# A change to a kernel

A Trainium2 kernel in Tile. Each change is traced through the code before it is run; then its result is given, and at the end why.

## The inputs

From the reference program:

~~~python
D_MODEL = 1024
BATCH = 1
SEQ = 128
DEPTH = 2
DEC_BATCH = 1
DEC_SEQ = 256
PAST_LEN = 128
GRID_W = 64
Q_BLOCK = 128
ROPE_BASE = 10000.0
EPS = 1e-6
N_BRANCH = 4
BRANCH_DIM = 256
RWKV_HEADS = 4
RWKV_HEAD_DIM = 64
RWKV_DIM = RWKV_HEADS * RWKV_HEAD_DIM
RWKV_DECAY_RANK = 64
RWKV_ICLR_RANK = 64
RWKV_GATE_RANK = 128
RWKV_GN_EPS = 64e-5
MLA_HEADS = 4
MLA_NOPE = 64
MLA_ROPE = 32
MLA_VDIM = 64
MLA_Q_RANK = 256
MLA_KV_RANK = 128
GQA_HEADS = 4
GQA_KV_HEADS = 2
GQA_HEAD_DIM = 64
NA_HEADS = 4
NA_HEAD_DIM = 64
NA_DIM = NA_HEADS * NA_HEAD_DIM
NA_WIN_H = 8
NA_WIN_W = 16
FFN_DIM = ((8 * D_MODEL + 3 * 256 - 1) // (3 * 256)) * 256
IN_WIDTHS = (RWKV_DIM, RWKV_DIM, RWKV_DIM, 2 * RWKV_DECAY_RANK, 2 * RWKV_ICLR_RANK, RWKV_GATE_RANK,
             MLA_Q_RANK, MLA_KV_RANK, MLA_ROPE,
             GQA_HEADS * GQA_HEAD_DIM, GQA_KV_HEADS * GQA_HEAD_DIM, GQA_KV_HEADS * GQA_HEAD_DIM,
             NA_DIM, NA_DIM, NA_DIM,
             N_BRANCH * D_MODEL)
~~~

The reference program's inputs, by name, type and shape:

~~~text
x_prompt: float32 [1, 128, 1024]
x_sample: float32 [1, 256, 1024]
c: float32 [1, 1024]
state_rwkv: float32 [1, 2, 2, 4, 64, 64]
cache_mla_ckv: float32 [1, 2, 128, 128]
cache_mla_kpe: float32 [1, 2, 128, 32]
cache_gqa_k: float32 [1, 2, 128, 2, 64]
cache_gqa_v: float32 [1, 2, 128, 2, 64]
cache_na_k: float32 [1, 2, 128, 4, 64]
cache_na_v: float32 [1, 2, 128, 4, 64]
c_ctx: float32 [1024]
w_mod: float32 [2, 1024, 6144]
b_mod: float32 [2, 6144]
norm_mix_pre: float32 [2, 1024]
norm_mix_post: float32 [2, 1024]
norm_ffn_pre: float32 [2, 1024]
norm_ffn_post: float32 [2, 1024]
w_in: float32 [2, 1024, 6944]
rwkv_w0: float32 [2, 2, 256]
rwkv_w2: float32 [2, 2, 64, 256]
rwkv_a0: float32 [2, 2, 256]
rwkv_a2: float32 [2, 2, 64, 256]
rwkv_g2: float32 [2, 128, 256]
rwkv_k_k: float32 [2, 256]
rwkv_k_a: float32 [2, 256]
rwkv_r_k: float32 [2, 4, 64]
rwkv_ln_g: float32 [2, 256]
rwkv_ln_b: float32 [2, 256]
mla_q_norm: float32 [2, 256]
mla_w_uq: float32 [2, 256, 384]
mla_kv_norm: float32 [2, 128]
mla_w_ukv: float32 [2, 128, 512]
gqa_q_norm: float32 [2, 64]
gqa_k_norm: float32 [2, 64]
na_rel_bias: float32 [2, 4, 15, 31]
w_branch: float32 [2, 4, 256, 1024]
w_out: float32 [2, 1024, 1024]
ffn_w_gate: float32 [2, 1024, 2816]
ffn_w_up: float32 [2, 1024, 2816]
ffn_w_down: float32 [2, 2816, 1024]
~~~

## The kernel

This version passes the check below. Parts that the changes do not touch are left out, as marked.

~~~python
import math
from contextlib import ExitStack
import numpy as np
import concourse.bass as bass
import concourse.tile as tile
from concourse import mybir
F32 = mybir.dt.float32
F32R = mybir.dt.float32r
I32 = mybir.dt.int32
AF = mybir.ActivationFunctionType
OP = mybir.AluOpType
AX = mybir.AxisListType
PSUM = bass.MemoryType.PSUM
# ... lines 14 to 17 left out
NP = 128
NL = 256
NT = NP + NL
FM = 22
SPANS = ((0, NP), (NP, NT))
GROUP_COLS = ((0, 128, 0), (128, 384, 1))
BR_D, BR_C, BR_B, BR_A = 3, 2, 1, 0
KORD = (0, 4, 1, 5, 2, 6, 3, 7)
# ... lines 26 to 31 stand in the diff
POOL_FFN = (3, 2)
WARM0 = 14
WARM1, WARM2, WARM3 = 3, 6, 3
WARM = (3, 6, 4, 4, 4, 6)
QV = (1, 1)
QUICK, LO_G, HI_V = 1, (5, 7), (2, 3, 4, 5, 6, 7)
# ... lines 38 to 42 left out
VMOD_IN = (range(0, 24), range(24, 32))
YORD = (0, 1, 2, 3, 5, 4, 6, 7)
Z_ORDER = ("vb", "k0", "r0", "va", "k1", "r1", "gq0", "gq1", "gk", "glo")
def _cols():
    r = np.arange
    z = {
        "wlo": r(768, 896), "alo": r(896, 1024), "glo": r(1024, 1152),
        "k0": r(256, 384), "k1": r(384, 512), "r0": r(0, 128), "r1": r(128, 256),
# ... lines 51 to 64 left out
    per = max(1, 1024 // width)
    return [(k, min(per, nk - k)) for k in range(0, nk, per)]
def layer_plan(l):
# ... lines 68 to 79 left out
    tiles = [(b, m) for b in GATE_ORDER for m in range(8)]
# ... lines 81 to 96 left out
    for m in range(3, FM):
        gemm("gate", m, KD, 128)
        gemm("up", m, KD, 128)
# ... lines 100 to 106 left out
def mod_unit(w, l, sg, part, k, width=256):
# ... lines 108 to 110 left out
    return a.reshape(128, 4, 512)[:, :, part * width:(part + 1) * width].reshape(128, 4 * width)
def unit_data(w, u):
# ... lines 113 to 115 left out
    elif kind == "wide_z":
        a = w["w_in"][l][k * 128:(k + 1) * 128, np.concatenate([COLS[c] for c in WIDE_Z])]
    elif kind == "wide_f":
        rows = slice(k * 128, (k + 1) * 128)
        a = np.concatenate([w["ffn_w_" + n][l][rows, m * 128:(m + 1) * 128] for n, m in WIDE_F], 1)
    elif kind == "mod":
        a = mod_unit(w, l, *what, k)
    elif kind == "br":
        b, h = what
        a = w["w_branch"][l, b]
        if b == BR_C:
            a = a.reshape(4, 64, D)[[0, 2, 1, 3]].reshape(256, D)
        a = a[:, h * 256:(h + 1) * 256].reshape(2, 128, 2, 128).transpose(1, 2, 0, 3)
    else:
        src = {"out": "w_out", "gate": "ffn_w_gate", "up": "ffn_w_up", "down": "ffn_w_down"}[kind]
        a = _tile_rows(w[src][l], k, n)[:, :, what * 128:(what + 1) * 128]
# ... lines 132 to 140 stand in the diff
    i0[:, C_IDENT:C_IDENT + 128] = np.eye(128)
    t = np.arange(NL)
    pos = np.stack([t // 64, t % 64], -1).astype(np.float32)
    def tables(rot):
        nf = rot // 4
        inv = 10000.0 ** (-np.arange(nf, dtype=np.float32) / nf)
        ang = (pos[:, :, None] * inv.astype(np.float32)).reshape(NL, rot // 2).astype(np.float32)
        return np.cos(ang).astype(np.float32), np.sin(ang).astype(np.float32)
    c[:, C_FLIP:C_FLIP + 128] = np.eye(128)[::-1]
    cg, sg = tables(64)
    p = np.arange(128)
# ... lines 152 to 157 left out
            c[i - 32, C_PERM + i] = 1.0
    cm, sm = tables(32)
    c[64:80, C_ROPEM:C_ROPEM + NL] = cm.T
    c[80:96, C_ROPEM:C_ROPEM + NL] = cm.T
    c[96:112, C_ROPEM:C_ROPEM + NL] = -sm.T
# ... lines 163 to 173 stand in the diff
    i0[:64, C_ONES + 3] = 1.0
    i0[64:, C_ONES + 4] = 1.0
    i0[:64, C_ONES + 5] = 1.0 / 64
    i0[64:, C_ONES + 6] = 1.0 / 64
    return i0, c
def bias_windows(rel):
    p, qb, i, c = np.ogrid[:128, :2, :4, :64]
    row = qb * 2 + 1 - p // 64
    q = 63 - p % 64
    c0 = np.clip(q - 8, 0, 48)
    inside = (c >= c0) & (c < c0 + 16) & (i >= 0) & (row >= 0)
# ... lines 185 to 199 left out
def host_arrays(w):
# ... lines 201 to 248 left out
    return {
        "w": np.concatenate([unit_data(w, u).reshape(-1) for u in whole_plan()]),
        "wm0": np.stack([np.concatenate([mod_unit(w, 0, 0, i // 4, i % 4 * 2 + j, 128) for j in range(2)], 1)
# ... lines 252 to 258 left out
        "bt": bias_windows(w["na_rel_bias"]),
# ... lines 260 to 266 left out
def build(tc, I, O):
# ... lines 268 to 270 left out
    PP = ent(tc.tile_pool(name="keep", bufs=1))
    PS = ent(tc.tile_pool(name="psum", bufs=1, space=PSUM))
    PD = ent(tc.tile_pool(name="dram", bufs=1, space=DRAM))
    V, S, G, T = nc.vector, nc.scalar, nc.gpsimd, nc.tensor
    def dma(out, in_):
        return nc.sync.dma_start(out, in_)
    def dap(t, off, ap):
        return bass.AP(tensor=t.tensor, offset=t.offset + off, ap=ap)
    def bank(tag, bufs, name="bank"):
# ... lines 280 to 289 left out
    def bk_rw(which=None):
        if which is None:
            flip[0] ^= 1
            which = "AB"[flip[0]]
        return bank("rw" + which, 1)
    cst = PP.tile([128, NCONST], F32, name="cst")
    cst0 = PP.tile([128, NCONST0], F32, name="cst0")
    ident = cst0[:, C_IDENT:C_IDENT + 128]
# ... lines 298 to 301 left out
    RB, HB = 3, 4
# ... lines 303 to 319 left out
        per = max(1, 512 // width)
# ... lines 321 to 330 left out
    def split_to(n, eng=None):
        while hst["split"] < min(n, len(HALVES)):
# ... lines 333 to 335 left out
            sl = slice(c, c + w)
            hi = PP.tile([128, 512], F32R, name="whi", tag="whi", bufs=HB)
            lo = PP.tile([128, 512], F32R, name="wlo_", tag="wlo_", bufs=HB)
# ... lines 339 to 361 left out
    PAR = {}
# ... lines 363 to 375 left out
    def load_rest(l, part=None, queue=nc.sync):
        p, dma = PAR[l], queue.dma_start
        if part in (None, 0) and l == 0:
# ... lines 379 to 388 left out
        V.scalar_tensor_tensor(y, t, 5.0, y, op0=OP.add, op1=OP.mult)
        V.tensor_mul(t, y, y)
        V.scalar_tensor_tensor(t, t, -0.5 * 0.375 ** 3, x, op0=OP.mult, op1=OP.mult)
        return V.scalar_tensor_tensor(y, t, 0.5625, y, op0=OP.add, op1=OP.mult)
    def small_tile(n, key, bufs=6):
        t = PP.tile([128, 32], F32, name="tiny", tag="tiny_" + key, bufs=bufs)
        return t[:, :n]
    def rstd_of(ps, n, eps, key="m"):
        x, y, t = small_tile(n, key), small_tile(n, key + "y", 2), small_tile(n, key)
        V.tensor_scalar(x, ps, eps, None, op0=OP.add)
# ... lines 399 to 413 left out
    def mod_mm(ps, raw, part, k, width=256):
# ... lines 415 to 436 left out
    def mod_copy(l, sg, part, width=256):
# ... lines 438 to 440 left out
    def mod_place(l, sg, part, mt, ps, width=256):
# ... lines 442 to 446 left out
        sl = slice(part * nt, (part + 1) * nt)
# ... lines 448 to 455 left out
    def scales(l, which, part=None, a=None):
        v, m, o = PAR[l]["vec"], MOD[l], which * 24
        if a is None:
            a = PP.tile([128, 8, 2], F32, name="A", tag="A", bufs=2)
        sl = slice(0, 8) if part is None else slice(part, 8, 4)
# ... lines 461 to 473 left out
    def sq_tile():
        return PP.tile([128, NT], F32, name="sq", tag="sq", bufs=2)
# ... lines 476 to 481 left out
    def high_low(u, a, b, k, quick, lo, hi=True, key=1, order=None):
        h = PP.tile([128, 2, NT], F32R, name="hk", tag="hk", bufs=8)
        for g, (c0, c1) in enumerate(SPANS):
# ... lines 485 to 490 left out
            last_hi[:] = [S.activation(h[:, 0, c0:c1] if quick else u[:, c0:c1], u[:, c0:c1], AF.Identity,
                                       scale=a[:, k, g:g + 1], bias=b[:, k, g:g + 1])]
# ... lines 493 to 501 left out
        ps, ps3 = ps
# ... lines 503 to 535 left out
    def post_norm(x, mg, ps):
        r = rstd_of(ps[:, 0:3], 3, 1e-6)
        rb = bk_rw()
        bcast_rows(rb, r)
        for m in YORD:
            V.tensor_mul(mg[m], mg[m], rb[:, :NT])
            (G if m < 5 else V).tensor_add(x[:, m, :], x[:, m, :], mg[m])
            (dma if m < 5 else nc.scalar.dma_start)(O["y"][:, m, :], x[:, m, :])
    def gemm(key, xs, evac, n=NT, bk=bk_mm):
        ps = bk()
        nk = len(xs)
        k = 0
        while k < nk:
# ... lines 549 to 551 left out
            while left:
                (hi, lo), (_, _, cols, _) = take_half(u)
                hn = cols // 128
                for j in range(hn):
                    wh, wl = hi[:, j * 128:(j + 1) * 128], lo[:, j * 128:(j + 1) * 128]
# ... lines 557 to 565 left out
    def wide(key, i, k, h):
# ... lines 567 to 571 left out
        for half in range(2):
            hi, lo = take_half(u)[0]
            for j in range(3):
                o = wide_ps[half * 3 + j][:, :NT]
                wh, wl = hi[:, j * 128:(j + 1) * 128], lo[:, j * 128:(j + 1) * 128]
# ... lines 577 to 579 left out
    def gemm_tok(key, xs, width, evac):
        ps = [bk_mm(), bk_mm(), bk_md()]
        k = 0
        while k < KD:
            u = next_unit(key)
            left = PLAN[u][4]
            while left:
                (hi, lo), (_, _, cols, _) = take_half(u)
                hn = cols // width
                for j in range(hn):
                    wh, wl = hi[:, j * width:(j + 1) * width], lo[:, j * width:(j + 1) * width]
# ... lines 591 to 638 left out
    def mixer(l, x, xspill, hs, M, merged_of):
        p = PAR[l]
        hz = [hs[k] for k in range(KD)]
        vec, small, cache, half, ka1 = p["vec"], p["small"], p["cache"], p["half"], p["ka1"]
        ready = set()
        Z = {}
# ... lines 645 to 651 stand in the diff
                 "nq0": "z4", "nq1": "z5", "nk0": "z6", "nk1": "z7", "gq0": "z8", "gq1": "z9", "gk": "z10",
                 "cq0": "z4", "cq1": "z6"}
        def z_evac(name):
            def f(ps):
                if name == "ckv":
                    Z[name] = M.tile([128, 512], F32, name="ck")
                    dma(Z[name][:, NT:], I["ckv"][l])
                    S.activation(Z[name][:, :NT], ps[:, :NT], AF.Copy)
# ... lines 660 to 663 left out
                elif name == "glo":
                    S.activation(Z[name], ps[:, :NT], AF.Tanh, scale=0.5)
                    V.tensor_scalar(Z[name], Z[name], 0.5, 0.5, op0=OP.mult, op1=OP.add)
                elif name in ("nq0", "nq1"):
                    S.activation(Z[name][:, 0:NP], ps[:, 0:NP], AF.Copy)
                    S.activation(rev(Z[name][:, NP:NT]), blocks(ps[:, NP:NT]), AF.Copy)
                else:
                    S.activation(Z[name], ps[:, :NT], AF.Copy)
# ... lines 672 to 676 left out
        def va_evac(ps):
            for t in range(3):
                S.activation(vA[:, t, :], ps[t][:, :288], AF.Copy)
            dma(vd[0].rearrange("(t p) v -> p t v", p=128), vA[:, :, 0:256])
            dma(O["kpe_o"][l], vA[:, 0, 256:288])
            Z["va"] = vA
        def vb_evac(ps):
            for t in range(3):
                S.activation(vB[:, t, :], ps[t][:, :384], AF.Copy)
            dma(O["gv_o"][l], vB[:, 0, 0:128])
            dma(O["nv_o"][l], vB[:, 0, 128:384])
            Z["vb"] = vB
        def gate_evac(b, m):
            def f(ps):
                gates[b, m] = M.tile([128, NT], F32, name="gate", tag="gate", bufs=LAG + 2)
                S.activation(gates[b, m], ps[:, :NT], AF.Tanh, scale=0.5)
            return f
        mref = []
        def main():
# ... lines 696 to 704 left out
            for i in range(len(tiles) + LAG):
# ... lines 706 to 716 left out
                if i >= LAG and (i - LAG) % 2:
                    b, m1 = tiles[i - LAG]
                    yield lambda: b in ready
                    if merged is None:
                        merged = merged_of()
                        mref.append(merged)
                    hi, lo = take_half(next_unit(("br", l, (b, m1 // 2))))[0]
                    for m in (m1 - 1, m1):
                        ps = bk_mm()
                        for k in range(2):
                            o = (m % 2) * 256 + k * 128
                            xh, xl = brs[b, k][:, 0, :], brs[b, k][:, 1, :]
                            T.matmul(ps[:, :NT], hi[:, o:o + 128], xh, start=(k == 0), stop=False)
                            T.matmul(ps[:, :NT], hi[:, o:o + 128], xl, start=False, stop=False)
                            T.matmul(ps[:, :NT], lo[:, o:o + 128], xh, start=False, stop=(k == 1))
                            yield
                        gt = gates.pop((b, m))
                        if b == GATE_ORDER[0]:
                            V.scalar_tensor_tensor(merged[:, m, :], gt, 1.0, ps[:, :NT], op0=OP.add, op1=OP.mult)
                        else:
                            V.scalar_tensor_tensor(gt, gt, 1.0, ps[:, :NT], op0=OP.add, op1=OP.mult)
# ... lines 738 to 744 left out
        def hi_lo(dst, ps):
            S.activation(dst[:, 0, :], ps, AF.Copy)
            V.tensor_sub(dst[:, 1, :], ps, dst[:, 0, :].bitcast(F32))
        def softmax_rows(sc, n, scale, src):
            e = M.tile([128, NT], F32, name="prob", tag="prob", bufs=2)
            mx, nb, sm, rc = (small_tile(1, "a") for _ in range(4))
            V.reduce_max(mx, src, axis=AX.X)
            V.tensor_scalar(nb, mx, -scale, None, op0=OP.mult)
            S.activation(e[:, :n], src, AF.Exp, bias=nb, scale=scale, accum_out=sm)
            V.reciprocal(rc, sm)
            V.tensor_scalar(e[:, :n], e[:, :n], rc, None, op0=OP.mult)
            return e
        def attention(b, scale, prep, q_of, k_of, v_of, bias_of=None):
            for pr in range(2):
# ... lines 759 to 761 left out
                def scores(qb):
                    ps = [bk_at(), bk_at()]
                    parts = []
                    for par in range(2):
                        own, ctx = k_of(pr, par)
                        if qb < 0:
                            parts.append([(0, 128, own[:, 0:128])])
                        elif ctx is None:
                            parts.append([(0, 384, own[:, 128:512])])
# ... lines 771 to 777 left out
                def soft(unit, ps):
# ... lines 779 to 783 left out
                    bt = bias_of(pr, par)
# ... lines 785 to 824 left out
                dst = out_tile(b, pr)
# ... lines 826 to 841 left out
        def attention_d():
            yield from wait_z("nq0", "nk0")
            bts = {}
            def prep(pr):
                yield from wait_z(f"nq{pr}", f"nk{pr}")
                dma(O["nk_o"][l][pr], Z[f"nk{pr}"][:, 0:128])
                for par in range(2):
                    h = pr * 2 + par
                    bt = M.tile([128, 2, 256], F32, name="bt", tag="kh", bufs=2)
# ... lines 851 to 883 left out
        def attention_c():
# ... lines 885 to 887 left out
            for nm in ("gk", "gq0", "gq1"):
# ... lines 889 to 891 left out
                t = sq_tile()
                V.tensor_mul(t[:, :NL], pb[:, 0:NL], cst[:, C_SING:C_SING + NL])
                V.tensor_mul(z, z, cst[:, C_COSG:C_COSG + NL])
# ... lines 895 to 900 left out
            def k_of(pr, par):
                s = slice(par * 64, par * 64 + 64)
                return Z["gk"][s, :], cache[s, K_GK:K_GK + 128]
            def v_of(pr, par, j):
                if j == 3:
                    return cache[:, K_GV + par * 64:K_GV + par * 64 + 64]
                return vB[:, j, par * 64:par * 64 + 64]
            yield from attention(BR_C, 64 ** -0.5, prep, q_of, k_of, v_of)
        def attention_b():
            yield from wait_z("va")
            kr = M.tile([128, 3, 32], F32, name="kr")
            t1 = M.tile([128, 4, 2, 16], F32, name="kt")
            cos = cst[:, C_KPE:C_KPE + 32].rearrange("p (t f) -> p t f", t=2)
            sin = cst[:, C_KPE + 32:C_KPE + 64].rearrange("p (t f) -> p t f", t=2)
            x1, x2 = vA[:, 1:3, 256:272], vA[:, 1:3, 272:288]
            V.tensor_copy(kr[:, 0, :], vA[:, 0, 256:288])
            V.tensor_mul(t1[:, 0], x1, cos)
            V.tensor_mul(t1[:, 1], x2, sin)
            V.tensor_mul(t1[:, 2], x1, sin)
            V.tensor_mul(t1[:, 3], x2, cos)
            V.tensor_sub(kr[:, 1:3, 0:16], t1[:, 0], t1[:, 1])
            V.tensor_add(kr[:, 1:3, 16:32], t1[:, 2], t1[:, 3])
# ... lines 923 to 926 left out
            for t in range(3):
                T.matmul(pk[64:96, t * 128:(t + 1) * 128], kr[:, t, :], ident, start=True, stop=True)
            kp = M.tile([128, 512], F32, name="kp")
            dma(kp[64:96, NT:], I["kpe"][l])
            S.activation(kp[64:96, 0:NT], pk[64:96, 0:NT], AF.Copy)
            yield 1
            ps = bk_at()
            for i, nm in enumerate(("cq0", "cq1")):
                sq = sq_tile()
                S.activation(sq, Z[nm], AF.Square)
                for t in range(3):
                    T.matmul(ps[:, t:t + 1], sq[:, t * 128:(t + 1) * 128], ones(1), start=(i == 0 and t == 0),
                             stop=(i == 1 and t == 2), skip_group_check=True)
                yield 2
            sq = sq_tile()
# ... lines 942 to 948 left out
            for i in range(2):
                z = Z[f"cq{i}"]
                V.scalar_tensor_tensor(z, z, vec[:, V_QN + i:V_QN + i + 1], pb[:, :NT], op0=OP.mult, op1=OP.mult)
            pb = bk_at()
            bcast_rows(pb, r[:, 3:6])
            V.scalar_tensor_tensor(ck[:, :NT], ck[:, :NT], vec[:, V_KVN:V_KVN + 1], pb[:, :NT],
                                   op0=OP.mult, op1=OP.mult)
            dma(O["ckv_o"][l], ck[:, 0:128])
            yield 3
            vm = M.tile([128, 4, 256], F32, name="vm", tag="v4")
            for j in range(4):
                pv_ = bk_at()
                T.matmul(pv_[:, 0:256], ck[:, j * 128:(j + 1) * 128], small[:, S_UV:S_UV + 256], start=True, stop=True)
                S.activation(vm[:, j, :], pv_[:, 0:256], AF.Copy)
                yield 1
            qh, kh = {}, {}
            def prep(pr):
                for par in range(2):
# ... lines 967 to 972 left out
                    S.activation(q[0:64, :], pq[0:64, :NT], AF.Copy)
                    S.activation(q[64:96, 0:NP], pq[64:96, 0:NP], AF.Copy)
                    t = sq_tile()
                    V.tensor_mul(q[64:96, NP:NT], pq[64:96, NP:NT], cst[64:96, C_ROPEM:C_ROPEM + NL])
                    V.tensor_mul(t[64:96, 0:NL], pq[96:128, NP:NT], cst[96:128, C_ROPEM:C_ROPEM + NL])
                    V.tensor_add(q[64:96, NP:NT], q[64:96, NP:NT], t[64:96, 0:NL])
# ... lines 979 to 982 left out
                for par in range(2):
                    kt = M.tile([128, 512], F32, name="kh", tag="kh", bufs=2)
                    S.activation(kt[0:64, :], pk2[par * 64:par * 64 + 64, :], AF.Copy)
# ... lines 986 to 996 left out
        def side_rwkv():
# ... lines 998 to 1001 left out
            for pr in range(2):
                pt_ = bk_rw()
                for t in range(3):
                    T.transpose(pt_[:, t * 128:(t + 1) * 128], Z[f"r{pr}"][:, t * 128:(t + 1) * 128], ident)
                hi_lo(out_tile(BR_A, pr), pt_[:, :NT])
                yield 2
            ready.add(BR_A)
        CDEC = -0.5 * math.exp(-0.5)
# ... lines 1010 to 1030 stand in the diff
            for d in range(2):
                ps = bk_rw()
                T.matmul(ps[:, :NT], small[d * 64:d * 64 + 64, S_W2 + pr * 128:S_W2 + (pr + 1) * 128],
                         Z["wlo"][d * 64:d * 64 + 64, :], start=True, stop=True)
                S.activation(lw[:, d, 1:385], ps[:, :NT], AF.Tanh, scale=0.5, bias=half[:, d * 2 + pr:d * 2 + pr + 1])
                yield 2
            V.tensor_scalar(lw[:, :, 1:385], lw[:, :, 1:385], CDEC, CDEC, op0=OP.mult, op1=OP.add)
            kk = M.tile([128, NT], F32, name="kk", tag="kk")
            V.tensor_scalar(kk, Z[f"k{pr}"], vec[:, V_KK + pr:V_KK + pr + 1], None, op0=OP.mult)
            sq = sq_tile()
            S.activation(sq, kk, AF.Square)
            ps = bk_rw()
# ... lines 1043 to 1046 left out
            cx = e4([128, 2, NT], "cx")
            mask = cst[:, C_SCAN:C_SCAN + NT]
            V.tensor_tensor_scan(cx[:, 0, :], lw[:, 0, 0:384], mask, 0.0, op0=OP.add, op1=OP.mult)
            V.tensor_tensor_scan(cx[:, 1, ::-1], lw[:, 1, 385:1:-1], mask, 0.0, op0=OP.add, op1=OP.mult)
            yield 2
            ps = bk_rw()
            bcast_pairs(ps, r)
            V.tensor_mul(kk, kk, ps[:, :NT])
            lwv = lw[:, :, 1:385]
            V.tensor_add(lwv, lwv, cx)
            ei = e4([128, 2, NT], "ei")
            S.activation(ei, lwv, AF.Exp, scale=-1.0)
# ... lines 1059 to 1094 stand in the diff
                ps = bk_rw()
                T.matmul(ps[:, :NT], small[d * 64:d * 64 + 64, S_A2 + pr * 128:S_A2 + (pr + 1) * 128],
                         Z["alo"][d * 64:d * 64 + 64, :], start=True, stop=True)
                S.activation(a[:, d, :], ps[:, :NT], AF.Tanh, scale=0.5,
                             bias=half[:, 4 + d * 2 + pr:4 + d * 2 + pr + 1])
                yield 1
            V.tensor_scalar(a, a, 0.5, 0.5, op0=OP.mult, op1=OP.add)
            kd = e4([128, 2, NT], "kd")
            G.tensor_scalar(kd, a, vec[:, V_KA + pr:V_KA + pr + 1], ka1[:, pr:pr + 1], op0=OP.mult, op1=OP.add)
            kz = Z[f"k{pr}"]
# ... lines 1105 to 1152 stand in the diff
                for t in range(3):
                    ps = bk_rw()
                    T.matmul(ps[:, 0:256], cst[:, C_FLIP:C_FLIP + 128], vA[:, 2 - t, 0:256], start=True, stop=True)
# ... lines 1156 to 1251 stand in the diff
            yb = e4([128, 3, 128], "yb")
            vv = e4([128, 3, 128], "vv")
            dma(yf, yd[0].rearrange("(t p) v -> p t v", p=128))
            dma(yb, yd[1].rearrange("(t p) v -> p t v", p=128))
            dma(vv, vd[0].rearrange("(t p) v -> p t v", p=128)[:, :, pr * 128:(pr + 1) * 128])
            yield 8
            pbn = bk_rw()
# ... lines 1259 to 1265 left out
            def b6(a):
                return a[:, :, None].to_broadcast([128, 6, 64])
            y6 = v6(yf)
            pyb = bk_rw()
            for t in range(3):
                T.matmul(pyb[:, t * 128:(t + 1) * 128], cst[:, C_FLIP:C_FLIP + 128], yb[:, 2 - t, :],
# ... lines 1272 to 1275 left out
            V.tensor_scalar(s1, s1, 1.0 / 64, None, op0=OP.mult)
# ... lines 1277 to 1281 left out
            V.tensor_scalar(s2, s2, 1.0 / 64, 64e-5, op0=OP.mult, op1=OP.add)
# ... lines 1283 to 1286 left out
            V.tensor_mul(yf, yf, lng[:, None, :].to_broadcast([128, 3, 128]))
            V.tensor_add(yf, yf, lnb[:, None, :].to_broadcast([128, 3, 128]))
# ... lines 1289 to 1291 left out
            pg = bk_rw()
# ... lines 1293 to 1295 left out
            V.tensor_mul(rr, yf.rearrange("p t v -> p (t v)"), pg[:, :NT])
# ... lines 1297 to 1300 left out
        for k in range(KD):
            h = PP.tile([128, 2, NT], F32R, name="hk", tag="hk", bufs=8)
            S.activation(h[:, 0, :], merged[:, k, :], AF.Copy, scale=0.5)
            V.scalar_tensor_tensor(h[:, 1, :], merged[:, k, :], 0.5, h[:, 0, :].bitcast(F32),
                                   op0=OP.mult, op1=OP.subtract)
# ... lines 1306 to 1310 left out
    def out_gemm(kind, l, xs, q, x, work, ztag, acc_tags, tags, stats=True):
        ps2, ps3 = bk_rw(), bk_o()
# ... lines 1313 to 1316 left out
        def tmp():
# ... lines 1318 to 1321 left out
        def evac(m):
            def f(ps):
                new = [tmp() for _ in range(3 if stats else 1)]
                S.activation(new[0], ps[:, :NT], AF.Square)
                t = work.tile([128, NT], F32, name=f"mg{m}", tag=f"{ztag}{m}")
                for g, (c0, c1) in enumerate(SPANS):
                    end[:] = [V.tensor_scalar(t[:, c0:c1], ps[:, c0:c1], q[:, m, g:g + 1], None, op0=OP.mult)]
# ... lines 1329 to 1363 left out
    def start(x, M):
        for h in range(4):
            dma(x[:, 2 * h:2 * h + 2, :], I["x"][:, 2 * h:2 * h + 2, :])
            if h == 0:
                dma(cst0, I["const0"])
# ... lines 1369 to 1377 stand in the diff
        load_params(0)
        load_quarter(1)
        fetch(nc.sync)
        ps = bk_rw("B")
        mod_ps[0, 0] = bk_rw("A")
        def mod_quarter(q, ks):
            for k in ks:
                mod_mm(mod_ps[0, 0], wm[q * 4 + k // 2][:, k % 2, :], q, k, 128)
# ... lines 1386 to 1399 left out
        S.activation(cth, cs, AF.Tanh, scale=0.5)
        V.scalar_tensor_tensor(cs, cth, 1.0, cs, op0=OP.add, op1=OP.mult)
        V.tensor_scalar(cs, cs, 0.5, None, op0=OP.mult)
# ... lines 1403 to 1412 left out
        pb = bk_rw("B")
# ... lines 1414 to 1419 left out
        a, first = scales(0, 0, 0)
        rb = M.tile([128, NT], F32, name="rb", tag="z1")
        S.activation(rb, pb[:, :NT], AF.Copy)
        hs = {}
        def wide_start(q):
            for j, k in enumerate((q, 4 + q)):
                wide(("wide_z", 0, None), 2 * q + j, k, hs[k])
                for part, step in enumerate(REST):
                    if step == 2 * q + j:
                        with tc.issue_after(last_split[0].ins):
                            load_rest(0, part, nc.scalar)
        for k in (0, 4):
            V.tensor_mul(x[:, k, :], x[:, k, :], pb[:, :NT])
        with tc.issue_after(first.ins):
            split_to(SPN)
            for q in range(4):
                if q:
                    mod_quarter(q, range(KD))
                    mod_place(0, 0, q, mod_copy(0, 0, q, 128), bk_rw("B"), 128)
# ... lines 1439 to 1457 left out
        for g in range(2):
            dma(csd[g].rearrange("(p k) -> p k", k=KD), csc[:, g * KD:(g + 1) * KD])
        return hs, sx
    x = PP.tile([128, KD, NT], F32, name="xm", tag="xm")
    for l in range(L):
        with tc.tile_pool(name=f"mix{l}", bufs=1) as M:
            if l == 0:
                hs, sx = start(x, M)
                xd = I["x"]
            else:
                xd = PD.tile([128, KD, NT], F32, name="xd", tag="xd", bufs=2)
                dma(xd, x)
# ... lines 1470 to 1475 left out
            dma(x, xd)
            mg, ps = out_gemm("out", l, ms, post_scale(l, 0), x, M, "z", ("zw", "za", "zg"), ("z8", "z9", "z10"))
            hs, sx = bridge(x, mg, ps, sx, scales(l, 1), shift(l, 1), ("wide_f", l, None))
        with tc.tile_pool(name=f"ffn{l}", bufs=1) as M:
# ... lines 1480 to 1484 left out
            dma(cb, bass.AP(tensor=csd.tensor, offset=csd.offset, ap=[[0, 128], [D, 2], [1, D]]))
            acc = M.tile([128, len(VMOD), 2], F32, name="acc")
            todo = list(VMOD_IN[l])
            def add_bias(t):
                (ml, m0), t0 = VMOD[t - 7], t - 7
                b = PAR[ml]["vec"][:, V_BMOD + m0:V_BMOD + m0 + 8, None]
                V.tensor_add(mod_tile(ml)[:, m0:m0 + 8, :], acc[:, t0:t + 1, :], b.to_broadcast([128, 8, 2]))
# ... lines 1492 to 1539 left out
def kernel(**inputs):
# ... lines 1541 to 1545 left out
    I = {k[3:]: nc.dram_tensor(k, a.shape, mybir.dt.from_np(a.dtype), kind="ExternalInput").ap()
# ... lines 1547 to 1562 left out
~~~

## The check

Each version is built for the chip and then run in the instruction-level simulator with its race detector on. The run must end, and the outputs must be finite and agree with the reference within bounds. A version can fail by a data race, a semaphore race, a deadlock, NaN or inf, wrong values, a read of memory that it has not written, or a refusal by the build. The simulator fills memory that was never written with NaN and refuses most reads of bytes that still belong to an earlier tile. Tile gives a tile its slot at its first write; tiles of one tag take their slots in the order in which the code first writes them, while other ready work may be reordered; a deadlock over slots is found when the kernel is built. The race detector takes semaphore waits and drains, with what follows from them, as order. Queue order serves between TensorE's matmuls and transposes, except in the row-tile case below; on another engine it does not order a compute instruction's write after an earlier compute instruction's read, whatever the distance. It also counts as data races, when nothing orders them, two engines on one PSUM bank and 32-partition quadrant, reads included; two matmuls from different row tiles of one tiling mode into one bank and quadrant; and two Pool instructions in which different Q7 cores both read or both write the same 16 partitions, the cores being counted from each operand's start partition. A wait on an engine's compute instruction covers its earlier compute instructions. Most reads of SBUF or PSUM bytes last written under another tensor's name are refused, padding included.

## Change 1, to the kernel above

~~~diff
--- before.py
+++ after.py
@@ -26,6 +26,7 @@
 WIDE_Z = ("nq0", "nk0", "nq1", "nk1", "wlo", "alo")
 WIDE_F = (("gate", 0), ("up", 0), ("gate", 1), ("up", 1), ("gate", 2), ("up", 2))
 GATE_ORDER = (BR_D, BR_C, BR_B, BR_A)
+CH, NC_ = 64, 6
 LAG = 2
 BEHIND = (1,)
 PACE_RW, PACE_AT = (1.14, 1.12), (1.3, 1.5)
@@ -132,9 +133,9 @@
     return a.reshape(128, -1)
 C_IDENT, C_ONES, NCONST0 = 0, 128, 136
 C_PERM, C_COSG, C_SING, C_ROPEM, C_KPE = 0, 128, 384, 640, 896
-C_MASK, C_SCAN = 960, 1024
-C_FLIP = 1408
-NCONST = 1536
+C_MASK, C_SCAN = 960, 1088
+C_FLIP = 1472
+NCONST = 1600
 def constants():
     c = np.zeros((128, NCONST), np.float32)
     i0 = np.zeros((128, NCONST0), np.float32)
@@ -163,11 +164,11 @@
     c[112:128, C_ROPEM:C_ROPEM + NL] = sm.T
     kt = np.stack([cm.reshape(2, 128, 16), sm.reshape(2, 128, 16)], 0)
     c[:, C_KPE:C_KPE + 64] = kt.transpose(2, 0, 1, 3).reshape(128, 64)
-    s = (p % 32)[:, None]
-    j = np.arange(32)[None]
-    c[:, C_MASK:C_MASK + 32] = s < j
-    c[:, C_MASK + 32:C_MASK + 64] = s <= j
-    c[:, C_SCAN:C_SCAN + NT] = (np.arange(NT) % 32 != 0)[None]
+    s = (p % CH)[:, None]
+    j = np.arange(CH)[None]
+    c[:, C_MASK:C_MASK + CH] = s < j
+    c[:, C_MASK + CH:C_MASK + 2 * CH] = s <= j
+    c[:, C_SCAN:C_SCAN + NT] = (np.arange(NT) % CH != 0)[None]
     i0[:, C_ONES] = 1.0 / 1024
     i0[:, C_ONES + 1] = 1.0 / 256
     i0[:, C_ONES + 2] = 1.0 / 128
@@ -645,7 +646,7 @@
         def zt(tag):
             return M.tile([128, NT], F32, name=tag, tag=tag)
         vA = M.tile([128, 3, 288], F32, name="vA", tag="v4")
-        vB = M.tile([128, 3, 384], F32, name="vB")
+        vB = M.tile([128, 3, 384], F32, name="vB", tag="vB")
         vd = PD.tile([2, NT, 256], F32, name="vd", tag="vd", bufs=2)
         gates, brs = {}, {}
         ztags = {"wlo": "zw", "alo": "za", "glo": "zg", "k0": "z0", "r0": "z1", "k1": "z2", "r1": "z3",
@@ -1010,21 +1011,19 @@
         IDX = ((0, 0), (0, 1), (1, 0), (1, 1))
         def chunk(g, d, i):
             if d == 0:
-                return (4 + i) if g == 0 else i
-            return i if g == 0 else 8 + i
+                return (2 + i) if g == 0 else i
+            return i if g == 0 else 4 + i
         def first(g, d):
             if d == 0:
                 return NP if g == 0 else 0
             return 0 if g == 0 else NL
         def slot0(i):
-            return i * 4 if i < 4 else 16 + (i - 4) * 2
+            return i * 4 if i < 2 else 8 + (i - 2) * 2
         def rwkv_pair(pr):
             def e4(shape, name):
                 return M.tile(shape, F32, name=name, tag="e4", bufs=4)
             def t6(name):
-                return M.tile([128, 2, 12, 64], F32, name=name, tag="t6", bufs=4)
-            def flat(t, d):
-                return t[:, d, :]
+                return M.tile([128, 2, NC_, 2 * CH], F32, name=name, tag="t6", bufs=3)
             yield from wait_z("wlo", "alo", f"k{pr}")
             lw = e4([128, 2, 386], "lw")
             V.memset(lw[:, :, 0::385], 0.0)
@@ -1059,36 +1058,39 @@
             S.activation(lwv, lwv, AF.Exp)
             S.activation(cx, cx, AF.Exp)
             yield 3
-            gs = M.tile([128, 24], F32, name="gs", tag="gs", bufs=2)
+            gs = M.tile([128, 12], F32, name="gs", tag="gs", bufs=2)
             for d in range(2):
                 for g in range(2):
-                    n = 8 if g == 0 else 4
                     if d == 0:
-                        base, step = (128 + 31, 32) if g == 0 else (31, 32)
+                        base, step = (NP + CH - 1, CH) if g == 0 else (CH - 1, CH)
                     else:
-                        base, step = (352, -32) if g == 0 else (96, -32)
+                        base, step = (NT - CH, -CH) if g == 0 else (NP - CH, -CH)
                     idx = g * 2 + d
                     def src(a, b):
                         lo = base + step * a
                         hi = base + step * (b - 1)
                         if step > 0:
-                            return lw[:, d, 1 + lo:2 + hi:32]
-                        return lw[:, d, 1 + hi:2 + lo:32][:, ::-1]
-                    V.tensor_copy(gs[:, idx:16:4], src(0, 4))
+                            return lw[:, d, 1 + lo:2 + hi:CH]
+                        return lw[:, d, 1 + hi:2 + lo:CH][:, ::-1]
+                    V.tensor_copy(gs[:, idx:8:4], src(0, 2))
                     if g == 0:
-                        V.tensor_copy(gs[:, 16 + idx:24:2], src(4, 8))
+                        V.tensor_copy(gs[:, 8 + idx:12:2], src(2, 4))
             yield from wait_z(f"r{pr}")
             bk_ = t6("BK")
             kr_ = t6("KR")
             def view(t, d, part):
-                v = t[:, d, :, part * 32:part * 32 + 32]
+                v = t[:, d, :, part * CH:part * CH + CH]
                 return v if d == 0 else v[:, ::-1, ::-1]
             def v3(a):
-                return a.rearrange("p (c t) -> p c t", t=32)
+                return a.rearrange("p (c t) -> p c t", t=CH)
+            def put(t, d, part, a, b):
+                for par in range(2):
+                    rows = slice(par * 64, par * 64 + 64)
+                    V.tensor_mul(view(t, d, part ^ par)[rows], v3(a)[rows], v3(b)[rows])
             rr = Z[f"r{pr}"]
             for d in range(2):
-                V.tensor_mul(view(kr_, d, 0), v3(kk), v3(cx[:, d, :]))
-                V.tensor_mul(view(kr_, d, 1), v3(rr), v3(lw[:, d, 1:385]))
+                put(kr_, d, 0, kk, cx[:, d, :])
+                put(kr_, d, 1, rr, lw[:, d, 1:385])
                 yield 2
             a = e4([128, 2, NT], "a")
             for d in range(2):
@@ -1105,48 +1107,53 @@
             for d in range(2):
                 V.tensor_mul(a[:, d, :], a[:, d, :], kk)
                 V.tensor_mul(kd[:, d, :], kd[:, d, :], kz)
-                V.tensor_mul(view(bk_, d, 0), v3(a[:, d, :]), v3(ei[:, d, :]))
-                V.tensor_mul(view(bk_, d, 1), v3(kd[:, d, :]), v3(ei[:, d, :]))
+                put(bk_, d, 0, a[:, d, :], ei[:, d, :])
+                put(bk_, d, 1, kd[:, d, :], ei[:, d, :])
                 yield 2
             bon = rr
             G.tensor_add(kd[:, 0, :], kd[:, 0, :], kd[:, 1, :])
             V.scalar_tensor_tensor(bon, kd[:, 0, :], ka1[:, 2 + pr:3 + pr], rr, op0=OP.mult, op1=OP.mult)
-            am = t6("AM")
-            bt = t6("BKT")
-            msk = cst[:, None, C_MASK:C_MASK + 64].to_broadcast([128, 8, 64])
-            amf, btf = (t.rearrange("p d c j -> p (d c) j") for t in (am, bt))
+            am = M.tile([128, 2, 2 * NC_, 2 * CH], F32, name="AM", tag="am")
+            bt = M.tile([128, 2, 2 * NC_, 64], F32, name="BKT", tag="t6", bufs=3)
+            def parts(a, par):
+                a = a.rearrange("p (q t) -> p q t", q=2)
+                return a[:, ::-1, :] if par else a
+            def ordered(t, d, c, par):
+                return t[par * 64:par * 64 + 64, d, c, :]
+            msk = cst[:, C_MASK:C_MASK + 2 * CH]
             for bi in range(3):
-                ps = bk_rw().rearrange("p (c j) -> p c j", j=64)
-                for s in range(8):
-                    d, c = divmod(bi * 8 + s, 12)
+                pss = [bk_rw("A"), bk_rw("B")]
+                for s in range(4):
+                    d, c = divmod(bi * 4 + s, NC_)
                     for par in range(2):
-                        rows = slice(par * 64, par * 64 + 64)
-                        T.matmul(ps[rows, s, :], bk_[rows, d, c, :], kr_[rows, d, c, :], start=True, stop=True)
-                V.tensor_mul(amf[:, bi * 8:bi * 8 + 8, :], ps, msk)
+                        T.matmul(pss[par][:, s * 128:(s + 1) * 128], ordered(bk_, d, c, par), ordered(kr_, d, c, par),
+                                 start=True, stop=True)
+                for par in range(2):
+                    V.tensor_mul(am[:, par, bi * 4:bi * 4 + 4, :].rearrange("p c (q t) -> p c q t", q=2),
+                                 pss[par].rearrange("p (c q t) -> p c q t", c=4, q=2),
+                                 parts(msk, par)[:, None].to_broadcast([128, 4, 2, CH]))
                 yield 2
             bd = PD.tile([48, 32, 32], F32, name="bd", tag="bd", bufs=2)
             for par in range(2):
-                dma(bd[par * 24:par * 24 + 24].rearrange("s r c -> r s c"), amf[par * 64:par * 64 + 32, :, 0:32])
-            bm = e4([96, 32, 32], "bm")
-            for h in range(2):
-                dma(bm[h * 48:h * 48 + 48], bd)
+                for h in range(2):
+                    r0, s0 = par * 64 + h * 32, (par * 2 + h) * 12
+                    dma(bd[s0:s0 + 12].rearrange("s r c -> r s c"), am[r0:r0 + 32, par, :, r0:r0 + 32])
+            bm = [e4([96, 16, 32], "bm%d" % i) for i in range(2)]
+            for i in range(2):
+                for h in range(2):
+                    dma(bm[i][h * 48:h * 48 + 48], bd[:, i * 16:i * 16 + 16])
             q = e4([96, 16, 32], "q")
             dma(q.rearrange("p a b -> p (a b)"), I["eye"])
             for bi in range(3):
-                ps = bk_rw().rearrange("p (s q j) -> p s q j", q=2, j=64)
+                ps = bk_rw().rearrange("p (c h j) -> p c h j", h=2, j=64)
                 for s in range(4):
-                    d, c = divmod(bi * 8 + s * 2, 12)
-                    T.transpose(ps[:, s].rearrange("p q j -> p (q j)"), bk_[:, d, c:c + 2, :], ident)
-                out = btf[:, bi * 8:bi * 8 + 8, :].rearrange("p (s t) j -> p s t j", t=2)
-                for par in range(2):
-                    for s in range(2):
-                        o, i = out[par * 64:par * 64 + 64, :, s], ps[s * 64:s * 64 + 64, :, par]
-                        if par:
-                            V.tensor_copy(o, i)
-                        else:
-                            S.activation(o, i, AF.Copy)
+                    d, c = divmod(bi * 4 + s, NC_)
+                    T.transpose(ps[:, s].rearrange("p h j -> p (h j)"), bk_[:, d, c, :], ident)
+                sl = slice(bi * 4, bi * 4 + 4)
+                S.activation(bt[:, 0, sl, :], ps[:, :, 0], AF.Copy)
+                V.tensor_copy(bt[:, 1, sl, :], ps[:, :, 1])
                 yield 3
-            uv = M.tile([128, 24, 64], F32, name="UV", tag="t6", bufs=4)
+            uv = M.tile([128, 2, 12, 64], F32, name="UV", tag="t6", bufs=3)
             yield from wait_z("va")
             if pr == 0:
                 vr = e4([128, 3, 256], "vr")
@@ -1156,96 +1163,117 @@
                     S.activation(vr[:, t, :], ps[:, 0:256], AF.Copy)
                 dma(vd[1].rearrange("(t p) v -> p t v", p=128), vr)
             for par in range(2):
-                rows = slice(par * 64 + 32, par * 64 + 64)
+                rows = slice(64 - par * 64, 128 - par * 64)
                 for idx, (g, d) in enumerate(IDX):
                     base = first(g, d)
                     src = vd[d][:, pr * 128 + par * 64:pr * 128 + par * 64 + 64]
-                    dma(uv[rows, idx:16:4, :], src[base:base + 128].rearrange("(i s) v -> s i v", s=32))
+                    dma(uv[rows, par, idx:8:4, :], src[base:base + 128].rearrange("(i s) v -> s i v", s=CH))
                     if g == 0:
-                        dma(uv[rows, 16 + idx:24:2, :],
-                            src[base + 128:base + 256].rearrange("(i s) v -> s i v", s=32))
+                        dma(uv[rows, par, 8 + idx:12:2, :],
+                            src[base + 128:base + 256].rearrange("(i s) v -> s i v", s=CH))
             yield 8
-            tmp = M.tile([96, 272], F32, name="stmp", tag="stmp")
+            tmp = M.tile([96, 136], F32, name="stmp", tag="rs")
             for i in range(31):
                 nr, ncol = i // 2 + 1, 31 - i
                 tv = tmp[:, :nr * ncol].rearrange("p (r c) -> p r c", c=ncol)
                 V.tensor_mul(tv, q[:, 0:nr, i:i + 1].to_broadcast([96, nr, ncol]),
-                             bm[:, i:i + 1, i + 1:32].to_broadcast([96, nr, ncol]))
+                             bm[i // 16][:, i % 16:i % 16 + 1, i + 1:32].to_broadcast([96, nr, ncol]))
                 V.tensor_sub(q[:, 0:nr, i + 1:32], q[:, 0:nr, i + 1:32], tv)
                 if i % 3 == 2:
                     yield 2
             qd = PD.tile([48, 32, 32], F32, name="qd", tag="qd", bufs=2)
             for h in range(2):
                 dma(qd[:, h::2, :], q[h * 48:h * 48 + 48])
-            qt = e4([128, 24, 32], "qt")
+            qt = e4([128, 12, 64], "qt")
             for par in range(2):
-                dma(qt[par * 64:par * 64 + 32], qd[par * 24:par * 24 + 24].rearrange("s r c -> r s c"))
+                V.memset(qt[par * 64 + 32:par * 64 + 64, :, 0:32], 0.0)
+                for h in range(2):
+                    r0, s0 = par * 64 + h * 32, (par * 2 + h) * 12
+                    dma(qt[r0:r0 + 32, :, h * 32:h * 32 + 32], qd[s0:s0 + 12].rearrange("s r c -> r s c"))
+            yield 4
+            q1 = sq_tile().rearrange("p (c j) -> p c j", j=32)
+            t1 = sq_tile().rearrange("p (c j) -> p c j", j=32)
+            def small_products(lhs, rhs, out, scale):
+                ps = bk_rw().rearrange("p (c j) -> p c j", j=32)
+                for c in range(12):
+                    for par in range(2):
+                        o = out(par, c)[1]
+                        T.matmul(ps[o, c, :], lhs(par, c), rhs(par, c), start=True, stop=True)
+                for par in range(2):
+                    dst, o = out(par, None)
+                    if par:
+                        V.tensor_scalar(dst, ps[o, 0:12, :], scale, None, op0=OP.mult)
+                    else:
+                        S.activation(dst, ps[o, 0:12, :], AF.Copy, scale=scale)
+            def lo(par):
+                return slice(par * 64, par * 64 + 32)
+            def hi(par):
+                return slice(par * 64 + 32, par * 64 + 64)
+            small_products(lambda par, c: qt[lo(par), c, 0:32], lambda par, c: ident[lo(par), lo(par)],
+                           lambda par, c: (q1[lo(par)], lo(par)), 1.0)
+            yield 2
+            small_products(lambda par, c: am[lo(par), par, c, hi(par)], lambda par, c: q1[lo(par), c, :],
+                           lambda par, c: (t1[hi(par)], hi(par)), 1.0)
+            yield 2
+            small_products(lambda par, c: t1[hi(par), c, :], lambda par, c: qt[hi(par), c, 32:64],
+                           lambda par, c: (qt[lo(par), :, 32:64], lo(par)), -1.0)
+            yield 2
             sS = M.tile([128, 4, 64], F32, name="S", tag="S", bufs=2)
             dma(sS[:, 0:2, :], I["state"][l][:, pr * 128:(pr + 1) * 128].rearrange("p (d v) -> p d v", d=2))
             V.memset(sS[:, 2:4, :], 0.0)
-            ysb = e4([128, 16, 64], "ysb")
+            ysb = e4([128, 8, 64], "ysb")
             yd = PD.tile([2, NT, 128], F32, name="yd", tag="yd", bufs=2)
-            yield 12
-            for i in range(8):
-                n = 4 if i < 4 else 2
+            yield 8
+            for i in range(4):
+                n = 4 if i < 2 else 2
                 s0 = slot0(i)
-                if i == 4:
-                    ysb = e4([128, 8, 64], "ysb2")
-                ry = bk_rw("A").rearrange("p (c j) -> p c j", j=64)
+                if i == 2:
+                    ysb = e4([128, 4, 64], "ysb2")
+                bks = [bk_rw(b).rearrange("p (h c j) -> p h c j", h=2, j=64) for b in "AB"]
+                ry, sp, up = [b[:, 0] for b in bks], bks[0][:, 1], bks[1][:, 1]
                 todo = [(idx, IDX[idx][1], chunk(*IDX[idx], i), par) for idx in range(n) for par in range(2)]
+                def own(par):
+                    return slice(par * 64, par * 64 + 64)
+                def other(par):
+                    return slice(64 - par * 64, 128 - par * 64)
                 for idx, d, c, par in todo:
-                    rows = slice(par * 64, par * 64 + 64)
-                    T.matmul(ry[rows, idx, :], kr_[rows, d, c, :], sS[rows, idx, :], start=(idx == 0),
+                    T.matmul(ry[par][:, idx, :], ordered(kr_, d, c, par), sS[own(par), idx, :], start=(idx == 0),
                              stop=False, skip_group_check=True)
                 for idx, d, c, par in todo:
-                    rows = slice(par * 64, par * 64 + 64)
-                    lo = slice(par * 64 + 32, par * 64 + 64)
-                    T.matmul(ry[rows, idx, :], am[lo, d, c, :], uv[lo, s0 + idx, :], start=False,
-                             stop=(idx == n - 1), skip_group_check=True)
+                    T.matmul(ry[par][:, idx, :], am[other(par), par, d * NC_ + c, :], uv[other(par), par, s0 + idx, :],
+                             start=False, stop=(idx == n - 1), skip_group_check=True)
                 rs = M.tile([128, 4, 64], F32, name="rs", tag="rs")
-                V.tensor_copy(rs[:, :n, :], ry[:, :n, :])
+                S.activation(rs[own(0), :n, :], ry[0][own(0), :n, :], AF.Copy)
+                V.tensor_copy(rs[own(1), :n, :], ry[1][own(1), :n, :])
                 yield 2
-                up = bk_rw("B").rearrange("p (c j) -> p c j", j=64)
-                for idx in range(n):
-                    g, d = IDX[idx]
-                    c = chunk(g, d, i)
-                    for par in range(2):
-                        rows = slice(par * 64, par * 64 + 32)
-                        T.matmul(up[rows, idx, :], qt[rows, d * 12 + c, :], rs[rows, idx, :], start=True, stop=True)
-                S.activation(uv[0:32, s0:s0 + n, :], up[0:32, :n, :], AF.Copy, scale=-1.0)
-                V.tensor_scalar(uv[64:96, s0:s0 + n, :], up[64:96, :n, :], -1.0, None, op0=OP.mult)
+                for idx, d, c, par in todo:
+                    T.matmul(up[own(par), idx, :], qt[own(par), d * NC_ + c, :], rs[own(par), idx, :], start=False,
+                             stop=True, skip_group_check=True)
+                S.activation(uv[own(0), 0, s0:s0 + n, :], up[own(0), :n, :], AF.Copy, scale=-1.0)
+                V.tensor_scalar(uv[own(1), 1, s0:s0 + n, :], up[own(1), :n, :], -1.0, None, op0=OP.mult)
                 yield 2
-                sp = bk_rw("B").rearrange("p (c j) -> p c j", j=64)
-                for idx in range(n):
-                    g, d = IDX[idx]
-                    c = chunk(g, d, i)
-                    for par in range(2):
-                        rows = slice(par * 64, par * 64 + 64)
-                        T.matmul(sp[rows, idx, :], bt[rows, d, c, :], uv[rows, s0 + idx, :], start=True, stop=True)
-                for idx in range(n):
-                    g, d = IDX[idx]
-                    c = chunk(g, d, i)
-                    for par in range(2):
-                        hi = slice(par * 64, par * 64 + 32)
-                        lo = slice(par * 64 + 32, par * 64 + 64)
-                        T.matmul(ry[lo, idx, :], am[hi, d, c, 32:64], uv[hi, s0 + idx, :], start=False, stop=True,
-                                 skip_group_check=True)
+                for idx, d, c, par in todo:
+                    T.matmul(sp[own(par), idx, :], bt[:, par, d * NC_ + c, :], uv[:, par, s0 + idx, :], start=False,
+                             stop=True, skip_group_check=True)
+                for idx, d, c, par in todo:
+                    T.matmul(ry[par][other(par), idx, :], am[own(par), par, d * NC_ + c, other(par)],
+                             uv[own(par), par, s0 + idx, :], start=False, stop=True, skip_group_check=True)
                 sn = M.tile([128, 4, 64], F32, name="S", tag="S", bufs=2)
                 V.tensor_add(sn[:, :n, :], sp[:, :n, :], sS[:, :n, :])
                 V.tensor_mul(sn[:, :n, :], sn[:, :n, :], gs[:, s0:s0 + n, None].to_broadcast([128, n, 64]))
-                ys0 = i * 4 if i < 4 else (i - 4) * 2
-                S.activation(ysb[:, ys0:ys0 + n, :], ry[:, :n, :], AF.Copy)
+                ys0 = i * 4 if i < 2 else (i - 2) * 2
+                for par in range(2):
+                    S.activation(ysb[other(par), ys0:ys0 + n, :], ry[par][other(par), :n, :], AF.Copy)
                 sS = sn
-                if i == 3:
+                if i == 1:
                     dma(O["state_o"][l][pr], sS[:, 2:4, :])
-                if i in (3, 7):
+                if i in (1, 3):
                     for par in range(2):
-                        rows = slice(par * 64 + 32, par * 64 + 64)
                         for idx in range(n):
                             g, d = IDX[idx]
-                            base = first(g, d) + (128 if i == 7 else 0)
-                            dma(yd[d][base:base + 128, par * 64:par * 64 + 64].rearrange("(i s) v -> s i v", s=32),
-                                ysb[rows, idx::n, :])
+                            base = first(g, d) + (128 if i == 3 else 0)
+                            dma(yd[d][base:base + 128, par * 64:par * 64 + 64].rearrange("(i s) v -> s i v", s=CH),
+                                ysb[other(par), idx::n, :])
                 yield 2
             ready.add(("rw", pr))
             yf = e4([128, 3, 128], "yf")
@@ -1369,9 +1397,15 @@
         dma(cs, I["c"])
         wm = []
         def load_quarter(q):
-            for i in range(q * 4, q * 4 + 4):
-                t = M.tile([128, 2, 512], F32, name="wm", tag=("t6", "e4")[i % 2], bufs=4)
-                dma(t, I["wm0"][i].rearrange("p (k c) -> p k c", k=2))
+            three = M.tile([128, 3, 2, 512], F32, name="wm", tag="am") if q % 2 == 0 else None
+            for i in range(4):
+                if i == 3:
+                    t = M.tile([128, 2, 512], F32, name="wm", tag=("vB", "v4")[q % 2])
+                elif three is not None:
+                    t = three[:, i]
+                else:
+                    t = M.tile([128, 2, 512], F32, name="wm", tag="t6", bufs=3)
+                dma(t, I["wm0"][q * 4 + i].rearrange("p (k c) -> p k c", k=2))
                 wm.append(t)
         load_quarter(0)
         fetch(nc.sync, 2)
~~~

### Trace

1. Hunks in order.
- Constants: `CH, NC_ = 64, 6`; mask widened to 128 columns, `C_SCAN` 1088, `C_FLIP` 1472, `NCONST` 1600.
- `vB` gets the explicit tag "vB".
- `chunk`, `slot0`: 4 trips in place of 8; "t6" becomes [128,2,6,128], bufs 3.
- `gs` 12 slots; `put` writes `bk_`, `kr_` with the halves swapped for par 1.
- `am` moves to tag "am", [128,2,12,128]; `bt` stays in "t6"; score matmuls go to banks rwA, rwB; `bd`, two `bm` tiles in "e4".
- `uv` [128,2,12,64]; `tmp` [96,136] in tag "rs"; `qt` [128,12,64]; new `small_products` on `bk_rw()` with two "sq" tiles.
- Chunk loop: `ry`, `sp`, `up` share two banks; `ysb`, `yd`.
- `load_quarter`: tags "am", "t6", "vB", "v4".

2. Constants. 960+128 = 1088, +384 = 1472, +128 = 1600. The ranges abut and none overlaps.

3. `tmp`. `nr*ncol` is 31 at i=0, 8·17 = 136 at i=14, 9·15 = 135 at i=16, 16 at i=30. The 136 columns hold the maximum. `bm[i // 16][:, i % 16 ...]` reads row i, loaded from `bd[:, i * 16:i * 16 + 16]`. `tmp` is last read before the first `rs` write, so one slot serves both.

4. Tag "t6", 3 slots. First writes run `bk_`/`kr_`, `bt`, `uv`. Is a fourth slot needed? `bk_` is last read by the transposes, whose results fill `bt`; `uv` is first written by DMA after that and takes the slot of `bk_`. `kr_`, `bt`, `uv` then live together: three.

5. Tag "e4", 4 slots. `bm0`, `bm1`, `q` are three; `a`, `kd`, `ei`, `lw` have ended their reads before. `vr` is the fourth and is released after its DMA to `vd[1]`; `qt` takes that slot or one of `bm`. In the loop `qt`, `ysb`, `ysb2` are live; `yf`, `yb`, `vv` follow releases that do not depend on them.

6. `load_quarter`. Quarter 0 uses "am" and "vB", quarter 1 three "t6" slots and "v4". Quarter 2 waits on the release of quarter 0, read by `mod_quarter(0, ...)`. The calls for quarters 2 and 3 are left out. Space per partition: "t6" falls from 4·6144 to 3·6144 bytes, "am" adds 12288, `cst` adds 256, "stmp" frees 1088; the pool total cannot be formed from the printed lines.

7. Score matmuls. par 0 reads partitions 0–63 into `pss[0]` (rwA), par 1 reads 64–127 into `pss[1]` (rwB). Each row tile owns its bank. `V.tensor_mul` into `am` has one PSUM input and one SBUF input, which is legal. All 12 slots of both par are written over bi = 0..2. For par 1, rows and columns 64–127 hold part 0, so `am[r0:r0 + 32, par, :, r0:r0 + 32]` with r0 = 0, 32, 64, 96 picks the four diagonal blocks; `parts(msk, 1)` puts `s < j` on columns 64–127 to match.

8. Evacuation into `bt`. `S.activation(bt[:, 0, sl, :], ps[:, :, 0], AF.Copy)` and `V.tensor_copy(bt[:, 1, sl, :], ps[:, :, 1])` read one PSUM tile on all 128 partitions from two engines. Is that a collision? Tile serializes same-bank accesses of two different engines within one tile, with a semaphore, and that orders the pair.

9. `qt`. Rows par·64+0..31 get columns 0–31 by DMA; rows +32..63 get columns 0–31 by memset and 32–63 by DMA; rows +0..31, columns 32–63 come from the third product. All bytes are written before the chunk loop reads `qt[own(par), ...]`. The products read only written blocks.

10. `small_products`, row tiles against quadrants, all in one bank per call.
- First call: rows 0–31 to output 0–31; rows 64–95 to output 64–95.
- Second: `am[lo(par), par, c, hi(par)]`, rows 0–31 to output 32–63; rows 64–95 to output 96–127.
- Third: `t1[hi(par)]`, rows 32–63 to output 0–31; rows 96–127 to output 64–95.
Different row tiles always land in different quadrants. Each matmul is a whole group with `start=True, stop=True`, so cleared bits lose nothing. ScalarE and VectorE evacuate different quadrants.

11. Chunk loop, written-bits. `ry[par][:, idx, :]` spans 128 partitions, and `start=(idx == 0)` clears the whole bank: rwA for par 0, rwB for par 1. The Trainium skill, "PSUM — Partial Sum Buffer", states that a matmul without the start flag overwrites where the bit is clear and adds where it is set. So `up` and `sp`, at columns 256–511 with `start=False`, overwrite once each, and the later `ry` matmuls add. The values hold.

12. Chunk loop, row tiles. Trip i=0, `todo` runs (idx 0, par 0), (0,1) … (3,1).
- First loop, bank rwA: `ordered(kr_, d, c, 0)` and `sS[own(0)]`, partitions 0–63, K=64, M=128, output on all four quadrants.
- Second loop, bank rwA: `am[other(par), par, ...]` and `uv[other(par), ...]`; `other(0)` is `slice(64, 128)`, K=64, M=128 (`am`'s last dimension is 128), same output.
- Bank rwB mirrors this: rows 64–127 first, then rows 0–63.
Both loops have the same tile shape, 64 rows by 128 columns, so one tiling mode, and they use different row tiles on the same bank and quadrants.

13. What orders these two loops? The last first-loop matmul into rwA is (idx 3, par 0); after it comes (3, par 1), then the second loop's (0, par 0) into rwA. No other engine touches the bank in between: the `rs` copies come after the second loop. The second loop's inputs, `am` from VectorE and the `uv` rows from DMA, were finished before the loop and do not follow from the first loop's matmuls. Only TensorE queue order remains, and the check does not accept it across row tiles. The Trainium skill, "PSUM — Partial Sum Buffer", says different row tiles cannot use one bank at once, that software must synchronize them, and that such writes into one bank and quadrant raise a collision. The removed code paired rows 0–63 (K=64) with `am[lo]` rows 32–63 (K=32), two different tile shapes; the new code makes both K=64 on opposite halves. The suspicion stands.

14. Remaining matmuls. `up`: rows `own(par)` to output `own(par)` in rwB, disjoint quadrants, and each waits on an `rs` copy that followed the second loop. The last `ry` loop puts rows 0–63 on rwA quadrants 2–3 and rows 64–127 on rwB quadrants 0–1, after the `uv` writes. `sp` uses K=128. `ysb[other(par)]` covers both halves, and `idx::n` gives 2 slots of 64 rows for the 128-row `yd` block at i=1 (8 slots, n=4) and i=3 (4 slots, n=2).

15. Weighing. Slots, indices, written bytes and accumulation bits close in steps 2–11. Space is unsummed and would be met at build, but the visible growth is about 5 KB against an unknown total. The unordered pair of step 13 arises at trip i=0 of the first pair in layer 0, since no printed line places a wait between the loops. The forecast is a PSUM bank conflict between row tiles, reported as a data race.

Verdict before the run: it fails with a data race (chance of passing: 22 in 100).

### Result

The version failed with a data race.

~~~text
PsumBankConflict: PSUM bank conflict (core 0): PE WRITE(bank_2083) and the earlier PE WRITE(bank_2083) both use PSUM bank 1, partitions 0-31, and nothing orders them: the earlier instruction is PE instruction #1015 and engine PE is only synchronized with PE instructions through #1009. PSUM collision: two Tensor Engine matmuls from different row tiles (stationary operands at SBUF partitions 0 and 64, tiling mode 64x128) write the same PSUM bank quadrant (partitions 0-127 and 0-127) without ordering. The PE array runs different row tiles of one tiling mode concurrently; on trn2 this is NRT error 1004 (PSUM_COLLISION) at 4 or more fp32 columns per matmul and silently wrong sums at 1-2 columns.
Prior Instruction I-2091 :  PE Matmult out=[dt.float32@bank_2083_set+192:[[512, 128], [1, 64]]] in=[dt.float32@S_1998_set+192:[[256, 64], [1, 64]], dt.float32@KR_1127_set+1280:[[1536, 64], [1, 128]]] start_tensor_calc=False stop_tensor_calc=False tile_size=(64, 128) tile_position=(0, 0) 
Current Instruction I-2093 :  PE Matmult out=[dt.float32@bank_2083_set:[[512, 128], [1, 64]]] in=[dt.float32@UV_1491_set+98304:[[1536, 64], [1, 64]], dt.float32@AM_1267_set+196864:[[3072, 64], [1, 128]]] start_tensor_calc=False stop_tensor_calc=False tile_size=(64, 128) tile_position=(64, 0)  update:S[PE_49]+=8
~~~

## Trying a fix

Step 13 found it: #1015 (I-2091) is step 12's idx 3, par 0 matmul from partition 0, and I-2093 the second loop's idx 0, par 0 from partition 64, both mode 64x128. Reading all 128 rows, with `uv`'s own rows zeroed first, removes the second row tile.

~~~diff
--- before.py
+++ after.py
@@ -1164,4 +1164,5 @@
                 dma(vd[1].rearrange("(t p) v -> p t v", p=128), vr)
             for par in range(2):
+                V.memset(uv[par * 64:par * 64 + 64, par, :, :], 0.0)
                 rows = slice(64 - par * 64, 128 - par * 64)
                 for idx, (g, d) in enumerate(IDX):
@@ -1241,5 +1242,5 @@
                              stop=False, skip_group_check=True)
                 for idx, d, c, par in todo:
-                    T.matmul(ry[par][:, idx, :], am[other(par), par, d * NC_ + c, :], uv[other(par), par, s0 + idx, :],
+                    T.matmul(ry[par][:, idx, :], am[:, par, d * NC_ + c, :], uv[:, par, s0 + idx, :],
                              start=False, stop=(idx == n - 1), skip_group_check=True)
                 rs = M.tile([128, 4, 64], F32, name="rs", tag="rs")
~~~

The second loop becomes mode 128x128, so queue order serves against the 64x128 matmuls. Each `uv` slot is used in one trip, and its own rows stay zero until `up` is copied in, so the sums keep their values if `am` is finite. The memset is now the first write of `uv`, after the readers of `bk_`; no space is added. A hidden fault later in the loop or in the unsummed parts remains the main risk. Chance of passing: 80 in 100.

The patched version passed the check.

The run confirms that the patched kernel builds, finishes without a race and gives right values; it was not run on a chip. The patch cures the fault: the second loop now uses one full-height tile, and the zeroed rows add nothing. It gives up the chance for second-loop matmuls of par 0 and par 1 to run side by side from two row tiles, and adds memsets. The two hunks were tested only together.

## Why change 1 failed

The Trainium skill, "PSUM — Partial Sum Buffer", gives the rule: matmuls from different row tiles of one tiling mode must not write one bank and quadrant without synchronization. The check does not take queue order as that synchronization. Before the change, 64 rows against 32 made two tiling modes, which the check does not count. At 64 fp32 columns, message and skill page both give error 1004 on a chip (not run).

The trace in hindsight. Steps 12 and 13 decided it, and step 13 named the pair reported.

One figure is wrong: the growth of about 5 KB in step 15. Step 6 leaves out the "e4" tag, whose largest printed tile falls from 4096 bytes (the old `bm`, `ysb` and `wm`) to 3088 (`lw`) in four slots, and `gs`, which halves in two slots. On the printed lines the net growth is nearer 1.2 KB. The forecast did not turn on it.

Step 6 rested on left-out lines: the loads of quarters 2 and 3, and the pool total. The results settle the space doubt of step 15 and the slot counts of steps 4 to 6, since the kernel was built and simulated. The patched version passed with the evacuation into `bt` from step 8 and the products of step 10 unchanged. The output values of the failing version, which steps 7 and 11 argued for, were not reported.

To carry over. When a change moves matmul operands to other SBUF partitions or alters their tile shape, list for each PSUM bank the row tile and tile shape of its matmuls. Two of one tiling mode from different row tiles onto the same quadrant need an order that follows from a wait or a drain. Otherwise they need one row tile, different banks or quadrants, or different tiling modes, as with the patch's full-height tile for one of them.
